# A change to a kernel

A Trainium2 kernel in raw Bass. Each change is traced through the code before it is run; then its result is given, and at the end why.

## The inputs

From the reference program:

~~~python
D_MODEL = 1024
BATCH = 1
SEQ = 1024
DEPTH = 1
GLA_HEADS = 4
GLA_KEY_DIM = D_MODEL // 2
GLA_VALUE_DIM = D_MODEL
GLA_HEAD_K = GLA_KEY_DIM // GLA_HEADS
GLA_HEAD_V = GLA_VALUE_DIM // GLA_HEADS
GATE_RANK = 16
GATE_NORMALIZER = 16.0
CHUNK = 64
POOL_GROUPS = 4
POOL_WIDTH = D_MODEL // 2
POOL_GROUP_W = POOL_WIDTH // POOL_GROUPS
POOL_OUT_GROUP_W = D_MODEL // POOL_GROUPS
POOL_WINDOWS = (2, 4, 8, 16)
N_BRANCHES = 2
D_FF = -(-8 * D_MODEL // (3 * 256)) * 256
IN_WIDTH = 2 * GLA_KEY_DIM + 2 * GLA_VALUE_DIM + 2 * GATE_RANK + POOL_WIDTH + N_BRANCHES * D_MODEL
EPS = 1e-6
ML_HEADS = 4
ML_QK = 64
ML_V = 128
ML_CONV = 4
ML_CHUNK = 64
MLA_HEADS = 8
MLA_NOPE = 64
MLA_ROPE = 32
MLA_V = 64
MLA_Q_RANK = 256
MLA_KV_RANK = 128
ROPE_THETA = 10000.0
Q_BLOCK = 128
D_FF_2 = 4 * D_MODEL
ML_WIDTH = ML_HEADS * ML_V
MLA_WIDTH = MLA_HEADS * MLA_V
MIX_WIDTH = ML_WIDTH + MLA_WIDTH
QK_COLS = 2 * ML_HEADS * ML_QK
GATE_COLS = 2 * ML_HEADS
_drawn_inputs = setup_inputs
def setup_inputs(seed=0):
    out = dict(first_inputs(seed))
    for name, value in second_inputs(seed + 1).items():
        if name != "x":
            out[name + "_2"] = value
    return out
def setup_inputs(seed=0):
    import zlib
    import numpy as np
    out = dict(_drawn_inputs(seed))
    spreads = {}
    factors = {'b_decay_fwd': 3.6,
     'b_decay_bwd': 3.493,
     'conv_b_2': 23.009,
     'q_norm_2': 6.955,
     'kv_norm_2': 4.3,
     'ml_head_norm_2': 8.0}
    for name, (base, spread) in spreads.items():
        noise = np.random.default_rng([zlib.crc32(name.encode()), seed]).standard_normal(out[name].shape)
        drawn = base * np.exp(spread * noise) if base else spread * noise
        out[name] = jnp.asarray(drawn.astype(out[name].dtype))
    for name, factor in factors.items():
        out[name] = (out[name] * factor).astype(out[name].dtype)
    return out
~~~

## The kernel

This version passes the check below. Parts that the changes do not touch are left out, as marked.

~~~python
import itertools
from contextlib import ExitStack
import concourse.bass as bass
from concourse import mybir
ALU = mybir.AluOpType
ACT = mybir.ActivationFunctionType
AX = mybir.AxisListType
F32 = mybir.dt.float32
F32R = mybir.dt.float32r
I32 = mybir.dt.int32
BF16 = mybir.dt.bfloat16
P = 128
D = 1024
T = 1024
# ... lines 15 to 40 left out
U_QKV = U_IN2 + N_IN2
U_WO2 = U_QKV + 16
U_END = U_WO2 + 2 + 2 * (KT - 2)
# ... lines 44 to 48 left out
for _i, (_name, _n) in enumerate(NORMS):
# ... lines 50 to 60 left out
IN_AT = {pr: m for m, pr in enumerate(IN_SEQ)}
# ... lines 62 to 67 left out
IN_POST = {pw: n + 1 for n, pw in enumerate((p, what) for p, r in IN_SEQ for what in in_posts(p, r))}
IN_SUM = {pw: n + 1 for n, pw in enumerate((p, w) for p in range(N_INP) for w in (1, 3, 2, 4))}
# ... lines 70 to 74 left out
for _u in range(U_END):
    if _u != U_IN and not (U_QKV <= _u < U_WO2 and (_u - U_QKV) % 4 >= 2):
# ... lines 77 to 100 left out
AT = {pr: m for m, pr in enumerate(SEQ)}
# ... lines 102 to 105 left out
POST_AT = {pw: n for n, pw in enumerate(POSTS)}
# ... lines 107 to 115 left out
    for first, versions, at, free in ((0, (1, 2, 3), [order.index(r) for r in range(7)], 7),
                                      (P2, (4, 5, 6, 7), [5, 1, 2, 0, 4, 3, 6], 7)):
# ... lines 118 to 155 left out
SEMS = ("in_sum in_hi in_lo in_product in_first in_post t_fresh t_gained "
        "p_norm pt_out w_hi w_split unit_done sq_done sq_added norm_sum norm_mean rstd_ready hi_ready lo_ready "
# ... lines 158 to 165 left out
        "vh_t s_ready pt_ready pv_ready gates_loaded norm_row mv_loaded "
# ... lines 167 to 171 left out
LATER = {"sw_sum": ("z_log", 24), "sw_hi": ("e_ready", 32), "sw_lo": ("state_step", 56),
# ... lines 173 to 189 left out
         "pt_high_out": ("z_ready", 2 * GH),
# ... lines 191 to 203 left out
def two_block_kernel(nc, A, out):
# ... lines 205 to 231 left out
    with ctx:
        def sb(name, shape, dt=F32, c=ctx):
            return c.enter_context(nc.sbuf_tensor(name, shape, dt))
        S = {n: ctx.enter_context(nc.semaphore(n)) for n in SEMS}
# ... lines 236 to 253 left out
        PS = [ctx.enter_context(nc.psum_tensor(f"ps{i}", [P, T], F32)) for i in range(4)]
# ... lines 255 to 311 left out
        def at(name, shape, kb, dt=F32):
            return nc.alloc_sbuf_tensor_at(name, shape, dt, offset=LEFT + int(kb * KB))
        LEFT = 16512
        R0 = 75.5
# ... lines 316 to 329 left out
        wsums_ = {q: [at(f"sw_sum{q}_{i}", [P, 4 * P], kb) for i, kb in enumerate(kbs)] for q, kbs in sums_at.items()}
        first_, u2a, u2b, u3_ = [at(f"s_{n}", [P, HALF], kb) for n, kb in
# ... lines 332 to 335 left out
        sqa, sqb_, ssqA, ssqB = [at(n, [P, T], R0 + kb) for n, kb in
# ... lines 337 to 354 left out
        def load_unit(sp, u, src, nk=KT, parts=None):
            if u.c >= 2:
                sp.wait_ge(S["w_split"], u.times(1, -1))
# ... lines 358 to 363 left out
        def load_head(sp, h, i, parts):
            u, nk, s = head_unit(h, i)
            if h != 1:
                sp.wait_ge(S["w_split"], u.times(1, -3 if h else -1))
# ... lines 368 to 370 left out
        def split_head(pool, h, i):
# ... lines 372 to 382 left out
            pool.tensor_tensor(lo, r, hi.bitcast(F32), ALU.subtract).then_inc(S["w_split"], 1)
# ... lines 384 to 386 left out
        def split_unit(pool, u, nk=KT, pieces=1):
# ... lines 388 to 398 left out
            ins.then_inc(S["w_split"], 1)
# ... lines 400 to 403 left out
        def split_lo(pool, u):
            pool.wait_ge(S["w_hi"], u.times(1, 1))
            pool.tensor_tensor(wlo[:, u.par, :], raw[:, u.par, :], whi[:, u.par, :].bitcast(F32), ALU.subtract)\
                .then_inc(S["w_split"], 1)
        def mm_unit(pe, u, xhi, xlo, nk=KT, wait_k=None, pair=None, to=None, ks=None, w=None, begin=True, end=True,
                    halves=(0, 1), back=-1):
            pe.wait_ge(S["w_split"], u.times(1, 1))
            if pair is not None:
                pe.wait_ge(S["unit_out"][(u.c - 1) % 2], nth(u.c - 1))
            elif u.c >= 2:
                pe.wait_ge(S["unit_out"][u.par], u.nth(back))
            out = PS[u.par if pair is None else pair] if to is None else to
            ks = ks or tuple(range(nk))
            hi, lo = w or (whi[:, u.par, :], wlo[:, u.par, :])
            for k in ks:
# ... lines 419 to 421 left out
                for n, (w, x) in enumerate(((w_h, xhi), (w_h, xlo), (w_l, xhi))):
# ... lines 423 to 434 left out
        def norm_add(dve, name, k, src=None):
            m = SQ_BASE[name] + k
            sq = stage[:, m % 2, :] if src is None else src
# ... lines 438 to 446 left out
        def sum_tokens(pe, pair, tiles):
            for c in range(C):
                for k, src in enumerate(tiles):
# ... lines 450 to 489 left out
        def no_wait(eng, k):
# ... lines 491 to 494 left out
        def store_dve(dve, u, first, before, pair=None):
# ... lines 496 to 499 left out
            dve.tensor_tensor(stage[:, u.par, :], PS[u.par if pair is None else pair][:, :], rstd[:, :],
# ... lines 501 to 509 left out
        def all_stored(eng, counts):
            for i in range(2):
                eng.wait_ge(S["stored"][i], counts[i])
# ... lines 513 to 607 left out
        squares = [at(f"x_squares{i}", [P, T], R0 + kb)[:, :] for i, kb in enumerate((0, 4, 8, 12, 56, 60))]
# ... lines 609 to 669 left out
        def lr_half(pe, b):
            pe.wait_ge(S["lr_landed"], 18)
            pe.wait_ge(S["xt_ev"], C)
            for k in range(KT):
                operand_half(pe, k, b)
                for n, x in enumerate((h1hi, h1lo)):
# ... lines 676 to 698 left out
        def in_ring(t, m):
            if m == N_IN_SEQ - 1:
                return w_end[t is wlo][:, :]
# ... lines 702 to 723 left out
        def in_single_lo(dve, i):
            u = Step(U_IN + 1 + i)
            dve.wait_ge(S["w_hi"], u.c + 1)
            dve.tensor_tensor(wlo[:, u.par, :], raw[:, i, :], whi[:, u.par, :].bitcast(F32), ALU.subtract)\
               .then_inc(S["w_split"], 2 - i)
        def single_tile(pe, i, k, halves):
            u = Step(U_IN + 1 + i)
            wh, wl = [t[:, u.par, k * P:(k + 1) * P] for t in (whi, wlo)]
            for n, (w, x) in enumerate(((wh, h1hi), (wh, h1lo), (wl, h1hi))):
# ... lines 733 to 736 left out
        def single_half(pe, b):
            pe.wait_ge(S["w_split"], U_IN + 2)
# ... lines 739 to 745 left out
        def single_second(pe):
            pe.wait_ge(S["w_split"], U_IN + 3)
# ... lines 748 to 768 left out
        def in_pair_load(sp, p):
            if p < 2:
                sp.wait_ge(S["w_split"], U_IN + 2 + p)
            else:
                sp.wait_ge(S["in_lo"], IN_AT[p - 2, 6] + 1)
            for i, c in enumerate(IN_PAIRS[p]):
# ... lines 775 to 803 left out
        def in_sum(pool, p, which):
# ... lines 805 to 812 left out
            elif which == 2:
# ... lines 814 to 817 left out
            elif which == 3:
# ... lines 819 to 839 left out
        def in_lo(eng, m):
            eng.wait_ge(S["in_hi"], m + 1)
            eng.tensor_tensor(in_ring(wlo, m), in_block(*IN_SEQ[m]), in_ring(whi, m).bitcast(F32), ALU.subtract)\
# ... lines 843 to 850 left out
        def in_product(pe, m):
# ... lines 852 to 875 left out
            for k in range(4):
                wh, wl = in_ring(whi, m)[:, k * P:(k + 1) * P], in_ring(wlo, m)[:, k * P:(k + 1) * P]
                for i, (w, x) in enumerate(((wh, hi), (wh, lo), (wl, hi))):
# ... lines 879 to 962 left out
        def in_post(dve, p, what):
            r = {"u2": 1, "u3": 2, "22": 3, "11": 4, "21": 5, "12": 6}.get(what)
            if r is None:
# ... lines 966 to 968 left out
            else:
# ... lines 970 to 975 left out
                elif what == "11":
# ... lines 977 to 1122 left out
        def gla_pe(pe):
# ... lines 1124 to 1168 left out
            def keys_values(h, d):
                pe.wait_ge(S["kdtok_ready"], 2 * h + d + 1)
                pe.wait_ge(S["vtok_ready"], 2 * h + 2)
                for i, c in enumerate(order(d)[:C - 1]):
# ... lines 1173 to 1177 left out
            def output(h):
# ... lines 1179 to 1181 left out
                for e in range(2):
                    for c in range(C):
# ... lines 1184 to 1189 left out
                        for i, (w, x) in enumerate(terms):
# ... lines 1191 to 1201 left out
            def mid_unit(h, i, amid=None):
# ... lines 1203 to 1206 left out
                elif i == 0 and h:
                    pe.wait_ge(S["o_rstd"], h)
                elif i != 2 or h:
# ... lines 1210 to 1244 left out
        def gla_act(act):
# ... lines 1246 to 1261 left out
            def values(h, half):
                act.wait_ge(S["vt_ready"], 2 * h + half + 1)
                if h:
                    act.wait_ge(S["o_ready"], 2 * h)
                act.activation(vtok[:, 4 * half:4 * half + 4, :],
                               PS[2 + half][:, :].rearrange("p (c e) -> p c e", c=4), ACT.Copy)\
                   .then_inc(S["vtok_ready"], 1)
            for h in range(GH):
                for d in range(2):
# ... lines 1271 to 1276 left out
                    for i, (ready, src, scale) in enumerate(
# ... lines 1278 to 1287 left out
                    if d == 0:
                        values(h, 0)
                        if h == 0:
                            values(h, 1)
# ... lines 1292 to 1304 left out
                    if h and d == 0:
                        values(h, 1)
# ... lines 1307 to 1498 left out
        def merge_dve(dve):
# ... lines 1500 to 1506 left out
            def pool(g):
# ... lines 1508 to 1525 left out
                for n, (t, count) in enumerate(edges):
# ... lines 1527 to 1553 left out
        def wo_sp(sp):
# ... lines 1555 to 1564 left out
            for k in range(4, KT):
                if k == 6:
                    sp.wait_ge(S["w_split"], U_WO + KT)
# ... lines 1568 to 1593 left out
        def x1_spilled(eng, k):
            eng.wait_ge(S["x1_spilled"][k % 2], 16 * (k // 2 + 1))
        def wo_act(act):
            for k in range(KT):
# ... lines 1598 to 1614 left out
                elif k < KT - 1:
# ... lines 1616 to 1704 left out
        def f1_sp(sp):
            for p in range(P2):
# ... lines 1707 to 1721 left out
                if p == P1O + 1:
                    sp.wait_ge(*count("hid_stored", 0, 32 * ((N_HID1 + 1) // 2)))
                    for n, k in enumerate((1, 3)):
# ... lines 1725 to 1866 left out
        def f1_dve(dve):
# ... lines 1868 to 1895 left out
            for which, what in enumerate(OUTS_OF_PAIR[2:]):
# ... lines 1897 to 1907 left out
        def f1_in_dve(dve, p):
# ... lines 1909 to 1926 left out
            for n, what in enumerate(OUTS_OF_PAIR[2:]):
# ... lines 1928 to 1936 left out
        def fin_ready(eng, n):
            eng.wait_ge(*count("s_post", posted(P1_LAST - 3 + n // 2, "21" if n == 6 else "12")))
# ... lines 1939 to 1983 left out
        def in2_weights_pool(pool, i):
            u = Step(U_IN2 + i)
            if i == 0:
# ... lines 1987 to 1990 left out
                pool.tensor_tensor(wlo_in2[:, :], raw_in2[:, :], whi_in2[:, :].bitcast(F32), ALU.subtract)\
                    .then_inc(S["w_split"], 1)
            else:
                split_lo(pool, u)
        def in2_weights_act(act):
            act.wait_ge(S["w_split"], U_IN2 + 1)
# ... lines 1997 to 2044 left out
        def in2_sp(sp):
            for j, t in enumerate(IN2_ORDER):
# ... lines 2047 to 2088 left out
        def in2_pe(pe):
            pe.wait_ge(*count("s_post", posted(P1_LAST - 1, "12")))
            for j in range(N_IN2):
# ... lines 2092 to 2097 left out
                if j == 8:
                    pe.wait_ge(S["g_step"], 2)
                    pe.wait_ge(S["rstd_ready"], NORM_AT["mix2"] + 1)
                    for w, row in enumerate((arow, mrow)):
# ... lines 2102 to 2199 left out
        def angles(dve, part):
# ... lines 2201 to 2213 left out
            for i, part in enumerate(TWO_PI):
# ... lines 2215 to 2220 left out
            dve.tensor_scalar(CSQ, CSQ, -PI, None, ALU.max).then_inc(S["ang_step"], 1)
        def lat_means(dve):
            for i, n in enumerate((2, 1)):
                dve.wait_ge(S["lat_sum"], i + 1)
                dve.tensor_scalar(tok(i), by_tile(PS[3 - i][:, :])[:, :, 0:1], 1.0 / (n * P), EPS,
                                  ALU.mult, ALU.add).then_inc(S["lat_mean"], 1)
                dve.wait_ge(S["lat_mean"], 3 * i + 1)
                dve.reciprocal(tok(i), tok(i)).then_inc(S["lat_mean"], 1)
                dve.wait_ge(S["lat_mean"], 3 * i + 2)
                diagonal(dve, lat_r[:, i, :], i).then_inc(S["lat_mean"], 1)
        def rope_key(dve):
            dve.wait_ge(S["rope_sin"], 1)
            dve.tensor_scalar(CS, CS, ptab[RP, 2:3], None, ALU.mult).then_inc(S["ang_step"], 1)
            dve.wait_ge(S["ang_step"], 11)
            dve.wait_ge(S["lat_loaded"], 32)
            dve.tensor_tensor(KROPE, acc[RO, 2, :], acc[RO, 0, :], ALU.mult).then_inc(S["ang_step"], 1)
            dve.tensor_tensor(acc[RO, 1, :], acc[SW, 2, :], acc[SW, 0, :], ALU.mult).then_inc(S["ang_step"], 1)
            dve.wait_ge(S["ang_step"], 13)
            dve.tensor_tensor(KROPE, KROPE, acc[RO, 1, :], ALU.add).then_inc(S["ang_step"], 1)
        def gates_sp(sp):
            sp.wait_ge(S["x_spilled"], 32)
            sp.wait_ge(S["stored"][U_IN2 % 2], stored2(0))
            sp.dma_start(CSQ.bitcast(I32), A["positions_2"].to_broadcast([64, T])).then_inc(S["mla_loaded"], 16)
            sp.dma_start(ptab, A["rope_table"]).then_inc(S["mla_loaded"], 16)
            sp.dma_start(ig, proj2[12 * P:12 * P + 4, :]).then_inc(S["gates_loaded"], 16)
            sp.dma_start(fz, proj2[12 * P + 4:12 * P + 8, :]).then_inc(S["gates_loaded"], 16)
            sp.dma_start(small[0:4, 60:61], A["b_gates_2"][:, 0:4].rearrange("a h -> h a"))\
              .then_inc(S["gates_loaded"], 16)
            sp.dma_start(small[0:4, 61:62], A["b_gates_2"][:, 4:8].rearrange("a h -> h a"))\
              .then_inc(S["gates_loaded"], 16)
        def rows_sp(sp):
            sp.wait_ge(S["g_step"], 4)
            sp.dma_start(r_d[0:4, :], rrow[0]).then_inc(S["r_stored"][0], 16)
            sp.dma_start(r_d[4:8, P:T], rrow[1][:, P:T]).then_inc(S["r_stored"][1], 16)
        def gates_act(act):
            act.wait_ge(S["gates_loaded"], 64)
            bf = small[0:4, 61:62]
            act.activation(lf, fz, ACT.Abs, bias=bf).then_inc(S["f_log"], 1)
            act.wait_ge(S["f_log"], 1)
            act.activation(lf, lf, ACT.Exp, scale=-1.0).then_inc(S["f_log"], 1)
            act.wait_ge(S["f_log"], 2)
            act.activation(lf, lf, ACT.Ln, bias=1.0).then_inc(S["f_log"], 1)
        def gates_dve(dve):
            dve.wait_ge(S["gates_loaded"], 64)
            bi, bf = small[0:4, 60:61], small[0:4, 61:62]
            dve.memset(on4, 1.0).then_inc(S["m_step"], 1)
            dve.wait_ge(S["m_step"], 1)
            dve.memset(by_tile(on4)[:, :, 0:1], 0.0).then_inc(S["m_step"], 1)
            dve.tensor_scalar(ig, ig, bi, None, ALU.add).then_inc(S["m_step"], 1)
            dve.wait_ge(S["f_log"], 1)
            dve.tensor_scalar(fz, fz, bf, 0.0, ALU.add, ALU.min).then_inc(S["m_step"], 1)
            dve.wait_ge(S["f_log"], 3)
            dve.wait_ge(S["m_step"], 4)
            dve.tensor_tensor(lf, fz, lf, ALU.subtract).then_inc(S["m_step"], 1)
            dve.wait_ge(S["m_step"], 5)
            dve.tensor_tensor_scan(mrow, lf, ig, 0.0, ALU.add, ALU.max).then_inc(S["m_step"], 1)
        def rows_dve(dve):
            dve.wait_ge(S["m_step"], 6)
            dve.tensor_tensor_scan(grow, on4, lf, 0.0, ALU.mult, ALU.add).then_inc(S["g_step"], 1)
            dve.wait_ge(S["g_step"], 1)
            dve.tensor_tensor(arow, ig, grow, ALU.subtract).then_inc(S["g_step"], 1)
            dve.tensor_tensor(rrow[0], grow, mrow, ALU.subtract).then_inc(S["g_step"], 1)
            dve.wait_ge(S["g_step"], 3)
            dve.tensor_tensor(by_tile(rrow[1])[:, 1:C, :], by_tile(rrow[0])[:, 1:C, :],
                              by_tile(mrow)[:, 0:C - 1, P - 1:P].to_broadcast([4, C - 1, P]), ALU.add)\
               .then_inc(S["g_step"], 1)
        def conv_dve(dve, t):
            dve.wait_ge(S["ml_consts"], 1)
            dve.wait_ge(*count("conv_loaded", 16))
            dve.wait_ge(S["am_t"], 1)
            for i in range(2):
                dve.wait_ge(S["r_stored"][i], 16)
            dve.tensor_scalar(cq[:, t, :], cb[:, t, 3:3 + T], col("conv_w_2", 12 + t), col("conv_b_2", t),
                              ALU.mult, ALU.add).then_inc(S["conv_step"], 1)
            for k in range(3):
                dve.wait_ge(S["conv_step"], 4 * t + k + 1)
                dve.scalar_tensor_tensor(out=cq[:, t, :], in0=cb[:, t, k:k + T],
                                         scalar=col("conv_w_2", 4 * k + t), in1=cq[:, t, :],
                                         op0=ALU.mult, op1=ALU.add).then_inc(S["conv_step"], 1)
        ROT, VTH = x4[:, 0, :], x4[:, 3, :]
# ... lines 2301 to 2307 stand in the diff
            for h in range(8):
                q0 = h * 96
                load_head(sp, h, 0, [
                    (0, 96, w_uq[:, :, q0:q0 + 96]), (96, 112, w_uq[:, :, q0 + 80:q0 + 96]),
                    (112, 128, w_uq[:, :, q0 + 64:q0 + 80])])
                load_head(sp, h, 1, [(0, P, w_ukv[:, :, h * P:(h + 1) * P])])
                if h == 2:
                    sp.wait_ge(S["unit_done"], U_QKV)
                    sp.wait_ge(S["ang_step"], 14)
                    sp.dma_start(kT[RO, :, :], KROPE.rearrange("p (o t) -> p o t", o=1).to_broadcast([32, 8, T]))\
                      .then_inc(S["kr_copied"], 16)
        def mla_pool(pool):
            for h in range(8):
                for i in range(2):
                    split_head(pool, h, i)
            pool.wait_ge(S["pv_ready"], 16)
        def turned_values(h):
            return PS[3][:, h % 2 * HALF:h % 2 * HALF + HALF]
        def vt_act(act, h):
            act.wait_ge(S["vh_t"], h + 1)
            act.activation(Vt[:, :, h, :], turned_values(h).rearrange("p (c e) -> p c e", c=C), ACT.Copy)\
               .then_inc(S["vh_tok"], 1)
        def mla_act(act):
            act.wait_ge(S["unit_done"], U_QKV)
            act.wait_ge(S["cs_moved"], 1)
            for h in range(8):
                uq, uk = Step(U_QKV + 2 * h), Step(U_QKV + 2 * h + 1)
                if h == 3:
                    act.wait_ge(S["mq_stored"], 64)
                act.wait_ge(S["unit_done"], uq.times(1, 1))
                act.activation(qT[NOPE, h, :], q_bank(h)[NOPE, :], ACT.Copy).then_inc(S["q_copied"], 1)
                if h == 7:
                    act.activation(small[:, 52:53], ones[:, 0:1], ACT.Exp)
                act.wait_ge(S["unit_done"], uk.times(1, 1))
                act.activation(kT[NOPE, h, :], PS[uk.par][NOPE, :], ACT.Copy)
                if h:
                    act.wait_ge(S["vh_t"], h)
                act.activation(VTH[RP, :], PS[uk.par][RP, :], ACT.Copy).then_inc(S["unit_out"][uk.par], 1)
                if h:
                    vt_act(act, h - 1)
            vt_act(act, 7)
            for n, (h, i) in enumerate(NQ):
                N = (i + 1) * P
                act.wait_ge(S["s_stat"], n + 1)
                act.activation(x4[:, n % 4, 0:N], x4[:, n % 4, 0:N], ACT.Exp, bias=sm(n, 0), scale=-1.0,
                               accum_out=e_sum(n)).then_inc(S["p_ready"], 1)
                if n:
                    low_copy(act, n - 1)
                if n in WEIGH:
                    mixa(act, WEIGH[n])
                if n in (36, 40, 44, 48):
                    logs_act(act, (n - 36) // 4)
                if n in (56, 58):
                    query_weights_act(act, (n - 56) // 2)
            low_copy(act, 63)
        def sm(n, what):
            c = 40 + 3 * (n % 4) + what
            return small[:, c:c + 1]
        def e_sum(n):
            c = 8 * (n // 8 % 2) + 4 * (n % 2) + n % 8 // 2
            return sm(n, 1) if n >= LAST8 else esum[:, c:c + 1]
        def cuts(n):
            N = (NQ[n][1] + 1) * P
            if N > HALF:
                return slice(0, HALF), slice(HALF, N)
# ... lines 2373 to 2378 stand in the diff
        def low_copy(act, n):
            s = cuts(n)[0]
# ... lines 2381 to 2397 stand in the diff
        e_row = at("inverse_sums", [P, P], R0 + 62)[0:8, :]
        e_rows = at("inverse_sums_by_row", [P, HALF], R0 + 30)[:, :]
        e_turned_at = PS[2][0:8, T - P:T]
        LAST8 = 56
        WEIGH = {8 * q + (14 if q % 2 else 13): q for q in range(7)}
        def mixa(act, q):
            k, t, bank = half_of(q)
            if q < 7:
                act.wait_ge(*count("o_weighed", q + 1))
            else:
                act.wait_ge(S["pv_ready"], 8 * (q + 1))
            act.activation(m2hi[:, k, t], bank, ACT.Copy).then_inc(S["mixa_hi"], 1)
        def mixa_low(dve, q):
            k, t, bank = half_of(q)
            dve.wait_ge(*count("mixa_hi", q + 1))
            dve.tensor_tensor(m2lo[:, k, t], bank, m2hi[:, k, t].bitcast(F32), ALU.subtract)\
               .then_inc(S["mixa_lo"], 1)
        def mla_dve(dve):
            dve.wait_ge(S["unit_done"], U_QKV)
            dve.wait_ge(S["ang_step"], 11)
            dve.tensor_copy(ROT[RP, :], CS).then_inc(S["cs_moved"], 1)
            dve.wait_ge(S["cs_moved"], 1)
            for h in range(8):
                uq = Step(U_QKV + 2 * h)
                q = q_bank(h)
                dve.wait_ge(S["unit_done"], uq.times(1, 1))
                if h:
                    dve.wait_ge(S["q_rope"], h)
                if h == 7:
                    dve.wait_ge(S["kr_copied"], 16)
                dve.tensor_tensor(qT[RO, h, :], q[RO, :], ROT[RO, :], ALU.mult).then_inc(S["q_a"], 1)
                dve.wait_ge(*count("q_copied", h + 1))
                dve.tensor_tensor(x4[RO, 1, :], q[SW, :], ROT[SW, :], ALU.mult).then_inc(S["unit_out"][uq.par], 1)
                dve.wait_ge(S["unit_out"][uq.par], uq.nth())
                dve.wait_ge(*count("q_a", h + 1))
                dve.tensor_tensor(qT[RO, h, :], qT[RO, h, :], x4[RO, 1, :], ALU.add).then_inc(S["q_rope"], 1)
            def normalise(n):
                N = (NQ[n][1] + 1) * P
                dve.wait_ge(S["p_ready"], n + 1)
                dve.reciprocal(sm(n, 2), sm(n, 1)).then_inc(S["rs_inv"], 1)
                dve.wait_ge(S["rs_inv"], n + 1 - LAST8)
                dve.tensor_scalar(x4[:, n % 4, 0:N], x4[:, n % 4, 0:N], sm(n, 2), None, ALU.mult)\
                   .then_inc(S["p_norm"], 1)
            def inverses(q):
                dve.wait_ge(*count("e_turned", q + 1))
                if q:
                    dve.wait_ge(*count("e_stored", 16 * q))
                dve.reciprocal(e_row, e_turned_at).then_inc(S["e_inverse"], 1)
            def weigh(q):
                bank = half_of(q)[2]
                dve.wait_ge(S["pv_ready"], 8 * (q + 1))
                dve.wait_ge(*count("e_landed", 32 * (q + 1)))
                dve.tensor_tensor(bank, bank, e_rows, ALU.mult).then_inc(S["o_weighed"], 1)
            dve.wait_ge(S["ml_consts"], 3)
            dve.wait_ge(S["q_rope"], 8)
            for n, (h, i) in enumerate(NQ):
                N = (i + 1) * P
                dve.wait_ge(S["s_ready"], n + 1)
                if n == 3:
                    dve.wait_ge(S["vh_t"], 8)
                if n >= 4:
                    dve.wait_ge(S["pt_ready"], PIECES[n - 4])
                dve.tensor_tensor_reduce(x4[:, n % 4, 0:N], PS[n % 2][:, 0:N], mask_row[:, T - N:T], -QK_SCALE, BIG,
                                         ALU.add, ALU.min, sm(n, 0)).then_inc(S["s_stat"], 1)
                if n >= 2:
                    high_copy(dve, n - 2)
                if n > LAST8:
                    normalise(n - 1)
                if n % 8 == 3 and n > 3:
                    inverses(n // 8 - 1)
                if n in WEIGH:
                    weigh(WEIGH[n])
                if n - 2 in WEIGH:
                    mixa_low(dve, WEIGH[n - 2])
            high_copy(dve, 62)
            normalise(63)
            high_copy(dve, 63)
        def mla_pe(pe):
            def turn_values(h):
                uk = Step(U_QKV + 2 * h + 1)
                pe.wait_ge(S["unit_out"][uk.par], uk.nth())
                if h > 1:
                    pe.wait_ge(S["vh_tok"], h - 1)
                if h == 0:
                    pe.wait_ge(S["lat_rstd"], 2)
                for c in range(C):
                    tr = pe.transpose(turned_values(h)[:, c * 64:(c + 1) * 64], VTH[RP, c * P:(c + 1) * P],
                                      ident[RP, RP])
                tr.then_inc(S["vh_t"], 1)
            pe.wait_ge(*count("latent_lo", 3))
            for h in range(8):
                if h == 1:
                    pe.wait_ge(S["lat_rstd"], 2)
                mm_unit(pe, Step(U_QKV + 2 * h), m2hi, m2lo, 2, to=q_bank(h), back=-2 if h else -1,
                        w=head_weights(h, 0))
                if h:
                    turn_values(h - 1)
                mm_unit(pe, Step(U_QKV + 2 * h + 1), m2hi[:, 2:3, :], m2lo[:, 2:3, :], 1, w=head_weights(h, 1))
            def scores(n):
                h, i = NQ[n]
                N = (i + 1) * P
                if i == 0:
                    pe.wait_ge(S["q_rope"], h + 1)
                if n >= 2:
                    pe.wait_ge(S["s_stat"], n - 1)
                for b in range(0, N, HALF):
                    w = min(HALF, N - b)
                    mm = pe.matmul(PS[n % 2][:, b:b + w], qT[0:96, h, i * P:(i + 1) * P],
                                   kT[0:96, h, b:b + w], start=True, stop=True)
                mm.then_inc(S["s_ready"], 1)
            def turn(n):
                if n >= LAST8:
                    pe.wait_ge(S["p_norm"], n + 1 - LAST8)
                else:
                    pe.wait_ge(S["p_ready"], n + 1)
                blocks = range(NQ[n][1] + 1)
                for low in (True, False):
                    if cuts(n)[not low] is None:
                        continue
                    if n:
                        if low:
                            pe.wait_ge(S["pt_out"], LOW_OUT[n - 1])
                        else:
                            pe.wait_ge(*count("pt_high_out", HIGH_OUT[n - 1]))
                            if n >= 10:
                                pe.wait_ge(*count("e_inverse", (n - 2) // 8))
                            if n % 8 == 1 and n > 1:
                                turn_sums(n // 8 - 1)
                    for j in [j for j in blocks if place(n) or (j < 4) == low]:
                        tr = pe.transpose(PS[2][:, place(n) + j * P:place(n) + (j + 1) * P],
                                          x4[:, n % 4, j * P:(j + 1) * P], ident[:, :])
                    tr.then_inc(S["pt_ready"], 1)
            def turn_sums(q):
                c = 8 * (q % 2)
                pe.transpose(e_turned_at, esum[:, c:c + 8], ident[:, :]).then_inc(S["e_turned"], 1)
            def values(m):
                a, i = m // C, m % C
                if m == 0:
                    pe.wait_ge(S["vh_tok"], 8)
                if a and i in (0, 4):
                    pe.wait_ge(S["mixa_lo"], 2 * a - (1, 0)[i // 4])
                pe.wait_ge(S["pt_out"], LOW_OUT[2 * m + 1])
                pe.wait_ge(*count("pt_high_out", HIGH_OUT[2 * m + 1]))
                for j in range(i + 1):
# ... lines 2542 to 2548 stand in the diff
            pe.wait_ge(S["kr_copied"], 16)
            scores(0)
            turn_values(7)
            pe.wait_ge(S["unit_out"][par(U_QKV + 1)], Step(U_QKV + 15).nth())
            scores(1)
            pe.wait_ge(S["unit_out"][par(U_QKV)], Step(U_QKV + 14).nth())
            for n in range(64):
                if n + 2 < 64:
                    scores(n + 2)
# ... lines 2558 to 2564 stand in the diff
            values(31)
        E1 = P + 1
        NU = C - 1
        q2, k2 = [stage[:, 0, :], ssq[:, :]], [stage[:, 1, :], rstd[:, :]]
        logs = [at(f"log_weights{h}", [P, T], R0 + kb)[:, :] for h, kb in enumerate((8, 40, 12, 44))]
        qw_rows, qw = [acc[:, 4, :], acc[:, 5, :]], [acc[:, h, :] for h in range(4)]
        vTm = [kT[:, h, :] for h in range(4)]
        vtok2 = at("v_by_token", [P, 4, C, E1], R0 + 80)
        kw = [at(f"weighted_keys{h}", [P, NU, 64], R0 + kb) for h, kb in enumerate((128, 130, 0, 2))]
        state = [at(f"state{a}", [P, NU, E1], 24 + 4 * a) for a in range(2)]
        num = [at(f"numerators{i}", [P, C, E1], R0 + 64 + 4.25 * i) for i in range(2)]
        hsq = [at("num_squares", [P, C, P], R0 + 72.5)[:, :, :], by_tile(acc[:, 0, :])]
        hn = [at("h_mixed0", [P, T], 24)[:, :], at("h_mixed1", [P, T], R0 + 128)[:, :]]
        omT = [at(f"out_gate{h}", [P, T], R0 + kb)[:, :] for h, kb in enumerate((32, 36, 100, 104))]
        HS = 6
        BY_BANK = ((0, 1, 2), (3, 4, 5), (6, 7))
        UP, DOWN = slice(0, 64), slice(64, 128)
        def half_head(h):
            return (UP, DOWN)[h % 2]
        def bank_of(piece, i):
            b = 2 * (piece // 2 % 2) + piece % 2
            return PS[2 + b // 2][:, b % 2 * HALF + i * E1:b % 2 * HALF + (i + 1) * E1]
        def inverse_rows(sp, q):
            sp.wait_ge(*count("e_inverse", q + 1))
            if q:
                sp.wait_ge(*count("e_landed", 32 * q))
            sp.dma_start(e_d[:, :], e_row).then_inc(S["e_stored"], 16)
            sp.wait_ge(*count("e_stored", 16 * (q + 1)))
            if q:
                sp.wait_ge(*count("o_weighed", q))
            for s in range(2):
                rows = e_d[4 * s:4 * s + 4, :].rearrange("(o r) t -> o (r t)", o=1)
                sp.dma_start(e_rows[64 * s:64 * s + 64, :], rows.to_broadcast([64, HALF])).then_inc(S["e_landed"], 16)
        def mlstm_sp(sp):
            sp.wait_ge(S["mq_stored"], 64)
            for a in range(2):
                sp.dma_start(q2[a], mq_d[a * P:(a + 1) * P, :]).then_inc(S["qk_back"], 16)
                sp.dma_start(k2[a], mq_d[(2 + a) * P:(3 + a) * P, :]).then_inc(S["qk_back"], 16)
            for i in range(2):
                sp.wait_ge(S["r_stored"][i], 16)
            sp.wait_ge(S["unit_done"], U_WO2)
            for h in range(4):
                sp.dma_start(logs[h], r_d[h:h + 1, :].to_broadcast([P, T])).then_inc(S["r_bc_loaded"][h], 16)
            for q in range(5):
                inverse_rows(sp, q)
            sp.wait_ge(S["s_ready"], 48)
            for h in range(4):
                sp.dma_start(qw_rows[h // 2][half_head(h), P:T], r_d[4 + h:5 + h, P:T].to_broadcast([64, T - P]))\
                  .then_inc(S["qw_loaded"], 16)
            for h in range(4):
                sp.dma_start(vTm[h], proj2[(4 + h) * P:(5 + h) * P, :]).then_inc(S["mv_loaded"], 16)
            for q in range(5, 7):
                inverse_rows(sp, q)
            sp.wait_ge(S["pv_ready"], 64)
            for h in range(4):
                sp.dma_start(omT[h], proj2[(8 + h) * P:(9 + h) * P, :]).then_inc(S["r_bc_loaded"][h], 16)
        def logs_act(act, h):
            act.wait_ge(*count("logs_summed", 2 * h + 2))
            act.activation(logs[h], logs[h], ACT.Exp).then_inc(S["logs_exp"], 1)
        def query_weights_act(act, a):
            act.wait_ge(S["qw_loaded"], 64)
            act.activation(qw_rows[a][:, P:T], qw_rows[a][:, P:T], ACT.Exp).then_inc(S["qw_exp"], 1)
        def turned_at(h):
            return PS[h]
        def vtok_act(act, h):
            act.wait_ge(S["mv_t"], h + 1)
            act.activation(vtok2[:, h, :, 0:P], by_tile(turned_at(h)), ACT.Copy).then_inc(S["mv_tok"], 1)
        def gate_act(act, h):
            act.wait_ge(S["r_bc_loaded"][h], 16 + 32)
            act.activation(omT[h], omT[h], ACT.Sigmoid).then_inc(S["om_sig"], 1)
        def num_copy(act, h):
            if h >= 2:
                act.wait_ge(S["h_turned"], h - 1)
            for i, blocks in enumerate(BY_BANK):
                act.wait_ge(S["ho_ready"], 3 * h + i + 1)
                src = bank_of(3 * h + i + 1, 0)
                n = len(blocks) * E1
                bank = PS[2 + (3 * h + i + 1) // 2 % 2][:, (3 * h + i + 1) % 2 * HALF:(3 * h + i + 1) % 2 * HALF + n]
                act.activation(num[h % 2][:, blocks[0]:blocks[-1] + 1, :], bank.rearrange("p (c e) -> p c e", e=E1), ACT.Copy)\
                   .then_inc(S["num_copied"], 1)
# ... lines 2645 to 2711 left out
        def weighted_keys(dve, h):
            dve.wait_ge(*count("kt_turned", h // 2 + 1))
            dve.wait_ge(*count("logs_exp", h + 1))
            if h == 2:
                dve.wait_ge(S["pv_ready"], 62)
# ... lines 2717 to 2815 left out
        def turn_v(pe, h):
# ... lines 2817 to 2819 left out
            if h == 2:
                pe.wait_ge(S["pt_out"], LOW_OUT[63])
                pe.wait_ge(*count("pt_high_out", HIGH_OUT[63]))
# ... lines 2823 to 2853 left out
        def numerators(pe, h):
# ... lines 2855 to 2857 left out
            for i, blocks in enumerate(BY_BANK):
# ... lines 2859 to 2871 left out
        def turn_out(pe, h):
# ... lines 2873 to 2875 left out
            elif h == 1:
# ... lines 2877 to 2882 left out
        def mlstm_pe(pe):
# ... lines 2884 to 2893 left out
            mm_unit(pe, Step(U_WO2), m2hi, m2lo, ks=(4, 5), end=False)
# ... lines 2895 to 2898 left out
            mm_unit(pe, Step(U_WO2), m2hi, m2lo, ks=(6, 7), begin=False, end=False)
# ... lines 2900 to 2907 left out
        xt = [[stage[:, i, HALF:T] for i in range(2)],
              [at(f"x_turned{i}", [P, HALF], R0 + kb)[:, :] for i, kb in enumerate((32, 34, 36, 38, 52, 54, 0, 126))]]
        def step_of(t, n):
            return KT * t + n
        def wo2_sp(sp):
            for n, (j, t) in enumerate(TILES2):
                if n < 2:
                    continue
                load_unit(sp, Step(U_WO2 + n), w_out2[:, :, j * P:(j + 1) * P])
# ... lines 2917 to 2921 left out
        def wo2_pe(pe):
# ... lines 2923 to 2936 left out
            first, second = Step(U_WO2), Step(U_WO2 + 1)
# ... lines 2938 to 2943 left out
            for n in range(2, len(TILES2)):
                j, t = TILES2[n]
                mm_unit(pe, Step(U_WO2 + n), m2hi, m2lo, halves=(t,), wait_k=between[n] if n in between else None)
# ... lines 2947 to 2952 left out
        def half_sum(pe, t):
            m = SQ_BASE[PM[t]] + (KT, KT - 2)[t] - 1
            for i, src in enumerate((ssq[:, HT[t]], stage[:, m % 2, 0:HALF])):
# ... lines 2956 to 2984 left out
        def wo2_act(act):
            def tile(n):
                j, t = TILES2[n]
                u = Step(U_WO2 + n)
# ... lines 2989 to 2991 left out
                if t is None:
# ... lines 2993 to 3186 left out
        def pair_weights(sp, p):
# ... lines 3188 to 3190 left out
            elif p >= 2 and p not in (P2, P2 + 1):
# ... lines 3192 to 3194 left out
            for i, c0 in enumerate(cols_):
# ... lines 3196 to 3205 left out
        def weight_sums(pool, p, which):
# ... lines 3207 to 3216 left out
            elif which == 2:
# ... lines 3218 to 3224 left out
            elif p == P2:
# ... lines 3226 to 3254 left out
        def weight_lo(eng, m):
# ... lines 3256 to 3259 left out
            eng.wait_ge(*count("sw_hi", parted(m)))
            if m and low_on_dve(m) != low_on_dve(m - 1):
                eng.wait_ge(*count("sw_lo", parted(m - 1)))
            eng.tensor_tensor(wslo[ring(m)][:, 0:n], weight_block(p, r), wshi[ring(m)][:, 0:n].bitcast(F32),
# ... lines 3264 to 3273 left out
        def operand_ready(pe, p, r):
# ... lines 3275 to 3277 left out
            elif r in (0, 4) or p < P2 and r == 6:
                pe.wait_ge(*(count if p < P2 else count2)("b_lo", {0: 4, 4: 8, 6: 12}[r]))
            elif p < P2:
                pe.wait_ge(*count("t_lo", {3: 4, 1: 8, 2: 12, 5: 16}[r]))
            elif p > P2:
                pe.wait_ge(*count2("t_lo", PARTED.index(r) + 1))
            elif r == 6:
# ... lines 3285 to 3336 left out
        def product(pe, m):
# ... lines 3338 to 3350 left out
            for k in range(n):
                wh, wl = wshi[ring(m)][:, k * P:(k + 1) * P], wslo[ring(m)][:, k * P:(k + 1) * P]
                for i, (w, x) in enumerate(((wh, hi), (wh, lo), (wl, hi))):
# ... lines 3354 to 3388 left out
        def operand_load(sp, w, r):
            c = w - 1 if w < 4 else w - 4
            first = LAST[w] + 1
            if r == 0:
# ... lines 3393 to 3399 left out
                elif w == 1:
# ... lines 3401 to 3479 left out
        def f2_sp(sp):
            x3_sp(sp, 0, 2)
            sp.wait_ge(S["w_split"], U_END)
# ... lines 3483 to 3712 left out
        def end_squares(act, p):
            t = p - N_PAIR + 4
            act.wait_ge(*count("s_post", posted(p, "12")))
            for i, k in enumerate(OUT2[t]):
# ... lines 3717 to 3791 left out
        def end_sum(pe, h):
            pe.wait_ge(S["sq_added"], POST + 8)
            pe.wait_ge(*count("s_post", posted(P2_LAST, "11")))
            for n, src in enumerate((ssqe[:, HT[h]], block_square(2 + h))):
# ... lines 3796 to 3848 left out
        def _(sp):
# ... lines 3850 to 3859 left out
            for j in range(2):
                load_unit(sp, Step(U_WO2 + j), w_out2[:, :, j * P:(j + 1) * P])
# ... lines 3862 to 3866 left out
        def _(pool):
# ... lines 3868 to 3876 left out
            for j in range(2):
                split_unit(pool, Step(U_WO2 + j), pieces=4)
            mlstm_pool(pool)
            for n in range(2, len(TILES2)):
                split_lo(pool, Step(U_WO2 + n))
# ... lines 3882 to 3954 left out
~~~

## The check

Each version is built for the chip and then run in the instruction-level simulator with its race detector on. The run must end, and the outputs must be finite and agree with the reference within bounds. A version can fail by a data race, a semaphore race, a deadlock, NaN or inf, wrong values, a read of memory that it has not written, or a refusal by the build. The simulator fills memory that was never written with NaN and refuses most reads of bytes that still belong to an earlier tile. The race detector takes semaphore waits and drains, with what follows from them, as order. Queue order serves between TensorE's matmuls and transposes, except in the row-tile case below; on another engine it does not order a compute instruction's write after an earlier compute instruction's read, whatever the distance. It also counts as data races, when nothing orders them, two engines on one PSUM bank and 32-partition quadrant, reads included; two matmuls from different row tiles of one tiling mode into one bank and quadrant; and two Pool instructions in which different Q7 cores both read or both write the same 16 partitions, the cores being counted from each operand's start partition. A wait on an engine's compute instruction covers its earlier compute instructions. Most reads of SBUF or PSUM bytes last written under another tensor's name are refused, padding included.

## Change 1, to the kernel above

~~~diff
--- before.py
+++ after.py
@@ -2301,7 +2301,7 @@
         QK_SCALE = 96.0 ** -0.5
         qT = acc
         NQ = [(2 * a + s, i) for a in range(4) for i in range(C) for s in range(2)]
-        turned_p = [at(f"p_turned{n}", [P, T], kb)[:, :] for n, kb in enumerate((R0, R0 + 32, R0 + 4, R0 + 36))]
+        turned_p = [at(f"p_turned{n}", [P, T], kb)[:, :] for n, kb in enumerate((R0, R0 + 32, R0 + 4, R0 + 36, 32, 36))]
         def q_bank(h):
             return PS[h % 2 * 2]
         def mla_sp(sp):
@@ -2373,6 +2373,14 @@
             return (slice(0, N), None) if n % 2 == 0 else (None, slice(HALF, HALF + N))
         def place(n):
             return HALF if NQ[n][1] < 4 and n % 2 else 0
+        SIX = 24
+        PLACE_OF = [n % 4 if n < SIX else (4, 5, 2, 3, 0, 1)[(n - SIX) % 6] for n in range(64)]
+        USED_BY = [max((k for k in range(n) if PLACE_OF[k] == PLACE_OF[n]), default=None) for n in range(64)]
+        def place_free(eng, n):
+            if USED_BY[n] is not None:
+                eng.wait_ge(S["pv_ready"], USED_BY[n] + 1)
+            elif n >= SIX:
+                eng.wait_ge(S["w_split"], U_WO2 + 2)
         LOW_OUT = list(itertools.accumulate(int(cuts(n)[0] is not None) for n in range(64)))
         HIGH_OUT = list(itertools.accumulate(int(cuts(n)[1] is not None) for n in range(64)))
         PIECES = list(itertools.accumulate(sum(c is not None for c in cuts(n)) for n in range(64)))
@@ -2381,17 +2389,15 @@
             if s is None:
                 return
             act.wait_ge(S["pt_ready"], PIECES[n] - (cuts(n)[1] is not None))
-            if n >= 4:
-                act.wait_ge(S["pv_ready"], n - 3)
-            act.activation(turned_p[n % 4][:, s], PS[2][:, s], ACT.Copy).then_inc(S["pt_out"], 1)
+            place_free(act, n)
+            act.activation(turned_p[PLACE_OF[n]][:, s], PS[2][:, s], ACT.Copy).then_inc(S["pt_out"], 1)
         def high_copy(dve, n):
             s = cuts(n)[1]
             if s is None:
                 return
             dve.wait_ge(S["pt_ready"], PIECES[n])
-            if n >= 4:
-                dve.wait_ge(S["pv_ready"], n - 3)
-            dve.tensor_copy(turned_p[n % 4][:, s], PS[2][:, s]).then_inc(S["pt_high_out"], 1)
+            place_free(dve, n)
+            dve.tensor_copy(turned_p[PLACE_OF[n]][:, s], PS[2][:, s]).then_inc(S["pt_high_out"], 1)
         def half_of(q):
             t = slice(q % 2 * HALF, q % 2 * HALF + HALF)
             return 4 + q // 2, t, PS[3][:, t]
@@ -2542,7 +2548,7 @@
                     for s in range(2):
                         c = place(2 * m + s) + j * P
                         mm = pe.matmul(PS[3][64 * s:64 * s + 64, i * P:(i + 1) * P], Vt[:, j, 2 * a + s, :],
-                                       turned_p[(2 * m + s) % 4][:, c:c + P], start=(j == 0), stop=(j == i))
+                                       turned_p[PLACE_OF[2 * m + s]][:, c:c + P], start=(j == 0), stop=(j == i))
                         if j == i:
                             mm.then_inc(S["pv_ready"], 1)
             pe.wait_ge(S["unit_out"][par(U_QKV)], Step(U_QKV + 12).nth())
@@ -2558,7 +2564,10 @@
                 turn(n)
                 if n >= 62:
                     turn_keys(pe, n - 62)
-                if n % 2 and n > 1:
+                if n % 2 and 1 < n < SIX + 2 or n == 63:
+                    values(n // 2 - 1)
+                elif n > SIX and n % 4 == 1:
+                    values(n // 2 - 2)
                     values(n // 2 - 1)
             turn_v(pe, 0)
             turn_v(pe, 1)
~~~

### Trace

1. The diff, hunk by hunk.
 - Hunk 1: `turned_p` grows from four to six [P, T] tensors. The new `p_turned4` and `p_turned5` sit at kb 32 and 36, i.e. LEFT + 32768 to LEFT + 40960, bytes 49280 to 57472.
 - Hunk 2: adds `SIX`, `PLACE_OF`, `USED_BY` and `place_free` (waits on `pv_ready` or `w_split`).
 - Hunk 3: `low_copy` (ScalarE) and `high_copy` (VectorE) take place and wait from these.
 - Hunk 4: `values` reads `turned_p[PLACE_OF[2*m+s]]`.
 - Hunk 5: PE issues `values` in pairs after n = 25.

2. The place table by hand. n = 0..23 gives n % 4. From 24 the cycle is 4,5,2,3,0,1.
 - n=24 takes place 4, `USED_BY` None. n=25 takes place 5, None. n=26 takes 2, last used by 22. n=27 takes 3, by 23. n=28 takes 0, by 20. n=29 takes 1, by 21.
 - n=30 takes 4, by 24; thereafter the user is n-6. The end: 58 is place 0, 59 place 1, 60 place 4, 61 place 5, 62 place 2, 63 place 3.
 - For n < 4 `USED_BY` is None and n < SIX, so there is no wait, as before. For 4..23 the wait is n-4+1 = n-3, the old number.

3. Does `pv_ready` ≥ k+1 mean that the matmuls of piece k have read its place? In `values(m)` the increment is on `j == i` for s=0, then s=1, so piece 2m+s gives count 2m+s+1. PE matmuls complete in program order, and the order of m stays ascending, so the count covers every older piece too. An older high-half writer on VectorE or low-half writer on ScalarE is covered through the values' own waits `LOW_OUT[2m+1]` and `HIGH_OUT[2m+1]`. Reuse is ordered.

4. Is every `values(m)` issued exactly once? n=3 gives 0; n=25 gives 11 by the first branch (25 < 26). n=27: 27 % 4 = 3, none. n=29: 29//2 = 14, so 12 and 13. n=33: 14, 15. n=61: 28, 29. n=63: first branch, 30. `values(31)` follows the loop. No gap and no repeat.

5. Can the copies starve PE? `turn(n)` waits at most for the copies through n-1.
 - n=28: copy 27 wants pv 24, from values(11) at n=25.
 - n=29: copy 28 wants pv 21.
 - n=31: copy 30 wants pv 25, from values(12), issued at 29.
 - n=33: copy 32 wants pv 27; values(13) at 29 gave 28.
 - In general at n ≡ 1 mod 4, pieces through n-6 are issued and copy n-1 needs n-7.
 - n=62 needs copy 61, pv 56, while 60 is issued. n=63 needs copy 62, pv 57.
 - The final values(31) needs copy 63, pv 58.
 There is no cycle here. With four places this batching would have stuck, but there are six.

6. DVE could block in `weigh` before PE reaches the later values. `WEIGH` positions are q0:14, q1:21, q2:30, q3:37, q4:46, q5:53, q6:62, and `weigh(q)` wants pv 8(q+1).
 - q=3 at DVE n=37 wants 32, i.e. values(15), PE iteration 33. That iteration wants `s_stat` 34 and the high copy of 31, the latter made at DVE n=33; both precede 37.
 - q=4 at 46 wants 40, values(19) at PE 41. q=5 at 53 wants 48, values(23) at PE 49. q=6 at 62 wants 56, values(27) at PE 57.
 The margin is four or more throughout, so the wait is reachable.

7. The reverse waits: `values` with i in (0, 4) waits for `mixa_lo` 2a-1 or 2a.
 - m=12 wants 2, made at DVE 23; values(12) is at 29.
 - m=16 wants 3, made at DVE 32; issue at PE 37.
 - m=20 wants 4, made at DVE 39, which needs `s_ready` 40, made in PE iteration 37; issue at PE 45.
 - m=24 wants 5 (DVE 48), issue 53. m=28 wants 6 (DVE 55), issue 61.
 All values run later than before, so these waits loosen. PS[3] remains guarded by the same counts.

8. The `w_split` wait at n=24 and 25. Pool runs `mla_pool`, which ends with `pv_ready` 16, then `split_unit` for U_WO2 and U_WO2+1, then `mlstm_pool`. Units count one each, and `f2_sp` waiting U_END at the end agrees, so the two splits bring U_WO2+2. pv 16 comes from values(7) at PE n=17, before copy 24. Could the weight loads stand behind SP's `pv_ready` 64? The order of SP's calls is left out. However `logs_act` waits for `logs_summed` at ScalarE n=36 and nothing in `mla_dve` sums them. That suggests `mlstm_pool`, after both splits; then the splits finish well before pv 64. The printed lines show no cycle, though that link is inferred.

9. Is it a semaphore race? The increment reaching U_WO2+2 is Pool's, in order; the next units are split later by Pool too. Here ScalarE and VectorE only wait, and monotone counts are met by one increment. It closes.

10. What else lives at kb 32 to 40? `state` ends at 28 plus 3612 bytes, below 32; `hn[0]` is 24 to 28. The declarations of `raw`, `whi` and `wlo` are left out. Waiting for the splits to complete fits an 8 KiB `raw` there: two [P, T] halves that Pool reads. If it were `whi` or `wlo`, the WO2 weights read by `mlstm_pe` would be destroyed; no printed line shows this.
 With `raw`, the next writer is `load_unit(sp, Step(U_WO2 + n))` in `wo2_sp`, whose wait `u.times(1, -1)` is U_WO2+1 for n=2 and is met early. `mlstm_sp` holds SP at `sp.wait_ge(S["pv_ready"], 64)` if it comes first on that queue, as the names suggest; the caller lines are left out. That count covers all reads of places 4 and 5.

11. Old places against later owners. `weighted_keys(h==2)` waits pv 62 before `kw[2]`, `kw[3]` at R0 and R0+2, inside place 0. The last user is now 58, count 59, so the guard is enough. `omT[0]`, `omT[1]` at R0+32, R0+36 cover places 1 and 3, loaded after pv 64. `logs` begin at R0+8, past place 2's end.

12. Legality and written bytes. Copies are PSUM to SBUF fp32 on ScalarE and VectorE, matmul operands are whole [P, P] blocks as before, and each is written under the same `p_turned` name. `place(n)` is used alike by writer and reader: n=25 has i=4, N=640, both cuts, place 0. No new space is added beyond bytes already in the map.

13. Weighing. Schedule, counts and indices close. The riskiest new access is the copy of piece 24 into `p_turned4` over kb 32; it is ordered by `eng.wait_ge(S["w_split"], U_WO2 + 2)` before and `pv_ready` 64 after. The remaining doubt is the unseen owner of that region. The forecast is that this version passes.

Verdict before the run: it passes the check (chance of passing: 80 in 100).

### Result

The version passed the check. It also gave the right result on a Trainium2 chip.

## Why change 1 passed

A near version read memory that it had not written, or went out of bounds:

~~~text
RuntimeError: Attempt to read data for sbuf tensor p_turned0_162 (id: 162) accessed memory that's potentially conflicting with
  - weighted_keys2_177 (line 313, 
~~~

From that version to this one:

~~~diff
--- before.py
+++ after.py
@@ -2375,5 +2375,5 @@
             return HALF if NQ[n][1] < 4 and n % 2 else 0
         SIX = 24
-        PLACE_OF = [n % 4 if n < SIX else (4, 5, 0, 1, 2, 3)[(n - SIX) % 6] for n in range(64)]
+        PLACE_OF = [n % 4 if n < SIX else (4, 5, 2, 3, 0, 1)[(n - SIX) % 6] for n in range(64)]
         USED_BY = [max((k for k in range(n) if PLACE_OF[k] == PLACE_OF[n]), default=None) for n in range(64)]
         def place_free(eng, n):
~~~

The tightest place is the end of the piece loop, where the weighted keys of heads 2 and 3 are written over place 0. `kw` puts them at R0 and R0 + 2, inside `p_turned0` at R0. Their guard in `weighted_keys` is `if h == 2: dve.wait_ge(S["pv_ready"], 62)`, which covers the value matmuls of pieces 0 to 61 only.

This version's cycle `(4, 5, 2, 3, 0, 1)` sends 58 to place 0, 59 to 1, 60 to 4, 61 to 5, 62 to 2 and 63 to 3. Place 0 is last read for piece 58, at count 59, so the wait for 62 is enough.

The near version's `(4, 5, 0, 1, 2, 3)` sends piece 62 to place 0. Its reads reach count 63, so the keys may be written while piece 62 is still needed. The message names that pair: a read of `p_turned0` against `weighted_keys2`. In the old `n % 4` rotation pieces 62 and 63 used places 2 and 3, so the same wait sufficed.

The deciding rule comes from the code: a wait frees a buffer only if its count covers the last reader. Within the rotation, `USED_BY[n] + 1` does this.

The trace in hindsight. Step 11 decided it: last user 58, count 59, against the wait for 62.

Step 6 is false: "q0:14, q1:21, q2:30, q3:37, q4:46, q5:53, q6:62" should read 13, 22, 29, 38, 45, 54, 61. Its margin of four still holds.

Step 7 is false: "made at DVE 23", 32, 39, 48, 55 should be 24, 31, 40, 47, 56; "needs s_ready 40, made in PE iteration 37" should be 41, in iteration 38. "All values run later than before" is false: `values(13)` stays at n = 29; from 12 to 28 only even ones move.

Step 12 is loose: "matmul operands are whole [P, P] blocks" holds for the `turned_p` operand only; `Vt[:, j, 2 * a + s, :]` has 64 columns. Nothing rests on it, since the change leaves that operand alone.

Steps 8 and 10 rest on left-out lines: Pool's `logs_summed`, the owner of kb 32 to 40, SP's order. The pass settles their outcome, not the owner's name.

To carry over. When a buffer rotation is reordered, recompute the last piece in each place and compare it with the fixed wait counts of later tensors that overlay those bytes.
